# A change to a kernel

A Trainium2 kernel in Tile. Each change is traced through the code before it is run; then its result is given, and at the end why.

## The inputs

From the reference program:

~~~python
D_MODEL = 1024
BATCH = 1
SEQ = 1024
DEPTH = 2
CHUNK = 64
Q_BLOCK = 128
ATTN_WIDTH = D_MODEL // 2
RWKV_WIDTH = D_MODEL - ATTN_WIDTH
ATTN_HEADS = 4
ATTN_HEAD_DIM = ATTN_WIDTH // (2 * ATTN_HEADS)
ROT_DIM = ATTN_HEAD_DIM // 4
ROPE_THETA = 500000.0
SUBLN_EPS = 1e-5
RWKV_HEAD_SIZE = 64
RWKV_HEADS = RWKV_WIDTH // RWKV_HEAD_SIZE
W_LORA = max(32, int(round(1.8 * RWKV_WIDTH ** 0.5 / 32)) * 32)
A_LORA = max(32, int(round(1.8 * RWKV_WIDTH ** 0.5 / 32)) * 32)
G_LORA = max(32, int(round(0.6 * RWKV_WIDTH ** 0.8 / 32)) * 32)
GN_EPS = 64e-5
RWKV_IN = 3 * RWKV_WIDTH + W_LORA + A_LORA + G_LORA
IN_W = 3 * ATTN_WIDTH + RWKV_IN
N_EXPERT_GROUPS = 4
EXPERTS_PER_GROUP = 8
N_EXPERTS = N_EXPERT_GROUPS * EXPERTS_PER_GROUP
TOP_K = 2
D_EXPERT = D_MODEL // 4
ROW_BLOCK = 128
NORM_EPS = 1e-6
kernel_name = "hymba_diffattn_rwkv7_hmoe_adaln"
~~~

The reference program's inputs, by name, type and shape:

~~~text
x: float32 [1, 1024, 1024]
c: float32 [1, 1024]
positions: int32 [1, 1024]
ada_w: float32 [2, 1024, 6144]
ada_b: float32 [2, 6144]
norm1_g: float32 [2, 1024]
norm2_g: float32 [2, 1024]
w_in: float32 [2, 1024, 3232]
w_out: float32 [2, 1024, 1024]
attn_lambda: float32 [2, 4, 64]
attn_subln_g: float32 [2, 128]
rwkv_shift_mu: float32 [2, 1696]
rwkv_w0: float32 [2, 512]
rwkv_w_up: float32 [2, 32, 512]
rwkv_a0: float32 [2, 512]
rwkv_a_up: float32 [2, 32, 512]
rwkv_g_up: float32 [2, 96, 512]
rwkv_k_k: float32 [2, 512]
rwkv_k_a: float32 [2, 512]
rwkv_r_k: float32 [2, 8, 64]
rwkv_lnx_g: float32 [2, 512]
rwkv_lnx_b: float32 [2, 512]
moe_w_group: float32 [2, 1024, 4]
moe_b_group: float32 [2, 4]
moe_w_router: float32 [2, 1024, 32]
moe_b_router: float32 [2, 32]
moe_w_gate: float32 [2, 32, 1024, 256]
moe_w_up: float32 [2, 32, 1024, 256]
moe_w_down: float32 [2, 32, 256, 1024]
final_g: float32 [1024]
~~~

## The kernel

This version passes the check below. Parts that the changes do not touch are left out, as marked.

~~~python
import itertools
import math
from contextlib import ExitStack
import numpy as np
import concourse.bass as bass
import concourse.tile as tile
from concourse import mybir
from concourse._compat import with_exitstack
F32 = mybir.dt.float32
F32R = mybir.dt.float32r
BF16 = mybir.dt.bfloat16
I32 = mybir.dt.int32
AF = mybir.ActivationFunctionType
OP = mybir.AluOpType
AX = mybir.AxisListType
PSUM = bass.MemoryType.PSUM
DRAM = bass.MemoryType.DRAM
T = 1024
D = 1024
NT = 8
NK = 8
L = 2
IN_W = 3232
RW0 = 1536
# ... lines 25 to 32 left out
class Trunk:
# ... lines 34 to 37 left out
    def pool(self, **kw):
        if kw.get("space") is not DRAM:
            kw["reuse_waits"] = "tile"
        return self.tc.tile_pool(**kw)
# ... lines 42 to 49 left out
        for _ in range(3):
# ... lines 51 to 90 left out
    def rotary_tables(self, work):
# ... lines 92 to 129 left out
        nc.vector.tensor_copy(self.cos[:, :, 1, :], self.cos[:, :, 0, :])
        nc.vector.tensor_scalar(self.sin[:, :, 0, :], self.sin[:, :, 1, :], -1.0, None, op0=OP.mult)
# ... lines 132 to 138 stand in the diff
        nc.vector.tensor_copy(cc, pt)
        th = work.tile([128, 8], F32, name="c_th")
# ... lines 141 to 144 left out
        nc.vector.tensor_copy(self.crep, cc[:, :, None].to_broadcast([128, 8, 32]))
        for l in range(L):
            self.mrow[l] = self.dram.tile([12, 4, 128], F32, name=f"mrow{l}")
            self.mv[l] = self.cst.tile([128, 16], F32, name=f"mv{l}")
    def modulation(self, l, blocks, wpool, work, psum, nk):
        nc, a = self.nc, self.a
        for b in blocks:
            ws = []
            for q in range(8 // nk):
                w = wpool.tile([128, nk, 512], F32, name="ada_w", tag="ada_w")
# ... lines 155 to 177 stand in the diff
    def params(self, l, work, psum):
        nc, a = self.nc, self.a
        rows = work.tile([42, 128], F32, name="prow", tag="prow")
        q = nc.scalar
        def put(r0, n, src):
            q.dma_start(rows[r0:r0 + n], src.rearrange("(t p) -> t p", p=128))
        mu = a["rwkv_shift_mu"][l]
        put(0, 8, a["norm1_g"][l])
        put(8, 12, mu[0:1536])
        q.dma_start(rows[20:21, 0:96], mu[1600:1696].unsqueeze(0))
        q.dma_start(rows[20:21, 96:128], mu[1536:1568].unsqueeze(0))
        for j in range(4):
            q.dma_start(rows[21:22, 32 * j:32 * j + 32], mu[1568:1600].unsqueeze(0))
        put(22, 4, a["rwkv_w0"][l])
        put(26, 4, a["rwkv_a0"][l])
        put(30, 4, a["rwkv_k_k"][l])
        put(34, 4, a["rwkv_k_a"][l])
        q.dma_start(rows[38:42], a["rwkv_r_k"][l].rearrange("(t h) n -> t (h n)", h=2))
        ps = psum.tile([128, 42], F32, name="prow_ps", tag="aa")
        nc.tensor.transpose(ps, rows, self.ident[0:42, 0:42])
        c = self.cst
        pv = c.tile([128, 42], F32, name=f"pv{l}")
        nc.vector.tensor_copy(pv, ps)
        om = c.tile([128, 14], F32, name=f"omu{l}")
        nc.vector.tensor_scalar(om, pv[:, 8:22], -1.0, 1.0, op0=OP.mult, op1=OP.add)
        hb = c.tile([128, 8], F32, name=f"hbias{l}")
        nc.vector.tensor_scalar(hb, pv[:, 22:30], 0.5, None, op0=OP.mult)
        ka = c.tile([128, 8], F32, name=f"ka{l}")
        nc.vector.tensor_scalar(ka[:, 0:4], pv[:, 34:38], -1.0, 1.0, op0=OP.mult, op1=OP.add)
        nc.vector.tensor_scalar(ka[:, 4:8], pv[:, 34:38], -1.0, None, op0=OP.mult)
        self.pv[l] = (pv, om, hb, ka)
    def use_params(self, l):
        pv, om, hb, ka = self.pv[l]
# ... lines 211 to 214 left out
    def norm1(self, l, tile_of, work, psum):
        nc = self.nc
        self.hh = [self.big.tile([128, T], F32R, name=f"hh{k}", tag=f"hh{k}") for k in range(NK)]
        self.hl = [self.big.tile([128, T], F32R, name=f"hl{k}", tag=f"hl{k}") for k in range(NK)]
        self.hd = self.dram.tile([8, 128, 2, NK, 128], F32, name=f"hd{l}")
        g1 = work.tile([128, 8], F32, name="g1")
        for g in range(2):
            xs = []
            for i in range(4):
# ... lines 224 to 230 left out
                if i % 2:
                    rs = self.rsqrt(work, ss, 2, NORM_EPS, 1.0 / D, "n1")
                    for q, x in enumerate(pair):
                        y = work.tile([128, D], F32, name="n1_y", tag="n1_y", bufs=4)
                        nc.vector.tensor_scalar(y, x, rs[:, q:q + 1], None, op0=OP.mult)
                        xs.append(y)
            if g == 0:
                nc.vector.scalar_tensor_tensor(g1, self.mv[l][:, 8:16], 1.0, self.pv[l][0][:, 0:8], op0=OP.add, op1=OP.mult)
            for k in range(NK):
                pt = psum.tile([128, 4, 128], F32, name="n1_t", tag="aa")
                for i in range(4):
                    nc.tensor.transpose(pt[:, i, :], xs[i][:, k * 128:(k + 1) * 128], self.ident)
                tmp = work.tile([128, 512], F32, name="n1_tmp", tag="n1_tmp", bufs=2)
# ... lines 244 to 254 stand in the diff
        for off, src in srcs:
            m = src.shape[1]
            (queue or nc.sync).dma_start(raw[:, :, off:off + m], src[128 * k0:128 * (k0 + nk)].rearrange("(k p) n -> p k n", p=128))
        hi = wp.tile([128, nk, n], F32R, name=f"{tag}_hi", tag=f"{tag}_hi", bufs=bufs)
        lo = wp.tile([128, nk, n], F32R, name=f"{tag}_lo", tag=f"{tag}_lo", bufs=bufs)
        nc.vector.tensor_copy(hi, raw)
        (lo_eng or nc.gpsimd).tensor_tensor(lo, raw, hi.bitcast(F32), op=OP.subtract)
        return hi, lo
    def proj_cm(self, w, psum):
        nc = self.nc
        hi, lo = w
        ps = psum.tile([128, T], F32, name="pj", tag="pj")
        for s in range(2):
            sl = slice(512 * s, 512 * s + 512)
            for k in range(NK):
                nc.tensor.matmul(ps[:, sl], hi[:, k, :], self.hh[k][:, sl], start=(k == 0), stop=False)
                nc.tensor.matmul(ps[:, sl], hi[:, k, :], self.hl[k][:, sl], start=False, stop=False)
                nc.tensor.matmul(ps[:, sl], lo[:, k, :], self.hh[k][:, sl], start=False, stop=(k == NK - 1))
        return ps
    def shift_mix(self, dst, ps, m, rows=128):
        nc = self.nc
# ... lines 276 to 294 stand in the diff
            self.sg = self.lay.tile([128, T], F32, name="sg", tag="sg")
# ... lines 296 to 303 stand in the diff
                for i in range(2):
                    for j, h in enumerate((self.hh, self.hl)):
                        for q in range(4):
                            nc.tensor.matmul(p2[32 * q:32 * q + 32, sl], wl2[:, 2 * q + i, :], h[2 * q + i][:, sl].bitcast(F32),
                                             start=(i == 0 and j == 0), stop=(i == 1 and j == 1), tile_position=(0, 32 * q))
            l2 = ep.tile([128, T], F32, name="l2")
            self.shift_mix(l2, p2, 13)
            w_up = ep.tile([128, 512], F32, name="w_up")
            nc.scalar.dma_start(w_up[96:128], a["rwkv_w_up"][l])
# ... lines 313 to 322 stand in the diff
            self.spill = []
            self.bsum = self.lay.tile([128, 4, 8, 2], F32, name="bsum", tag="bsum")
            for hp in range(4):
                krv(hp)
                sp = {n: self.dram.tile(sh, F32, name=f"sp_{n}{hp}", tag=f"sp_{n}{hp}_{l}") for n, sh in (
                    ("z", [128, 3, 2, 8, 128]), ("av", [128, 2, 8, 128]), ("dr", [128, 2, 16, 64]))}
                self.spill.append(sp)
# ... lines 330 to 336 stand in the diff
    def rwkv_half(self, l, hp, half, rp, ep, psum, krv, l1, l2, w_up, a_up, sp):
        nc = self.nc
        H = 512
        tk = slice(H * half, H * half + H)
        c8 = slice(8 * half, 8 * half + 8)
        def tl(name, shape=None, pool=rp):
            return pool.tile(shape or [128, H], F32, name=name, tag=name)
# ... lines 344 to 347 left out
        arv, bkb, rk = tl("arv", [128, 4, 8, 64]), tl("bkb", [128, 2, 8, 64]), tl("rk")
# ... lines 349 to 363 left out
        nc.scalar.activation(th, zw, AF.Tanh, bias=self.hw0[:, hp:hp + 1], scale=0.5)
        nc.scalar.activation(ta, za, AF.Tanh, bias=self.ha0[:, hp:hp + 1], scale=0.5)
        nc.vector.tensor_scalar(th, th, 1.0, None, op0=OP.add)
        nc.vector.tensor_tensor_scan(u, self.smul.rearrange("p c t -> p (c t)"), th, 0.0, op0=OP.mult, op1=OP.add)
        nc.scalar.activation(P, u, AF.Exp, scale=-0.5 * DECAY)
        nc.scalar.activation(u, u, AF.Exp, scale=0.5 * DECAY)
# ... lines 370 to 399 left out
        for src, dst in ((bkb, z[:, 0]), (arv[:, 2:4], avt)):
            for j in range(2):
                x = src[:, j].rearrange("p c t -> p (c t)")
                ps = psum.tile([128, 4, 128], F32, name="tp", tag="aa")
                for i in range(4):
                    nc.tensor.transpose(ps[:, i, :], x[:, 128 * i:128 * i + 128], self.ident)
                nc.scalar.copy(dst[:, j], ps)
        nc.scalar.dma_start(sp["z"][:, :, :, c4], z)
        nc.scalar.dma_start(sp["av"][:, :, c4], avt)
        bs = psum.tile([128, 4, 2], F32, name="bs", tag="aa")
# ... lines 410 to 416 stand in the diff
            for q in range(2):
                for par in range(2):
                    for blk in range(2):
                        p0 = 64 * q + 32 * par + 16 * blk
                        r0 = 64 * par + 32 * blk
                        yield 2 * b + q, blk, slice(p0, p0 + 16), slice(r0, r0 + 32)
        for hp, blk, ps, rs in blocks():
            nc.sync.dma_start(nt[ps], self.spill[hp]["z"][rs, 2, 0].rearrange("j i (h c) -> (i h) j c", h=2)[:, :, 32 * blk:32 * blk + 32])
        tt = work.tile([128, 32, 32], F32, name="sv_t", tag=tags[1])
        nc.gpsimd.memset(tt, 0.0)
        ttd = tt.rearrange("p a b -> p (a b)")[:, 0:1024:33]
        nc.vector.memset(ttd, 1.0)
# ... lines 429 to 437 stand in the diff
            nc.sync.dma_start(dst[:, rs, 32 * blk:32 * blk + 32], tt[ps])
            if blk == 0:
                nc.sync.dma_start(dst[:, rs, 32:64], tmp[ps])
    def clear_tinv(self, work):
        nc = self.nc
        z = work.tile([32, 16, 32], F32, name="zero")
        nc.gpsimd.memset(z, 0.0)
        self.tinv = [self.dram.tile([128, 8, 2, 64], F32, name=f"tinv{hp}") for hp in range(4)]
        for hp in range(4):
            for par in range(2):
                r0 = 64 * par + 32
                nc.gpsimd.dma_start(self.tinv[hp].rearrange("m i h c -> m (i h) c")[r0:r0 + 32, :, 0:32], z)
# ... lines 450 to 464 left out
    def rwkv_front(self, t, pool, psum):
        nc = self.nc
        aa, e, zz, dr, tt = t["aa"], t["e"], t["zz"], t["dr"], t["tt"]
        tu = tt.rearrange("p i h c -> p (i h) c")
        lo = [slice(64 * p, 64 * p + 32) for p in range(2)]
# ... lines 470 to 476 left out
        ps = psum.tile([128, 8, 32], F32, name="rb_q", tag="rb")
# ... lines 478 to 483 left out
        ps = psum.tile([128, 8, 64], F32, name="rb_x", tag="rb")
# ... lines 485 to 489 left out
        ps = psum.tile([128, 8, 32], F32, name="rb_t", tag="rb")
# ... lines 491 to 528 left out
    def rwkv_back(self, hp, half, t, pool, psum):
# ... lines 530 to 551 left out
        ps = psum.tile([128, 4, 128], F32, name="rb_y", tag="rb")
# ... lines 553 to 575 left out
        nc.vector.tensor_tensor(y3, y3, rs.unsqueeze(2).to_broadcast([128, 8, 64]), op=OP.mult)
# ... lines 577 to 584 left out
        ps = psum.tile([128, 4, 128], F32, name="rb_gt", tag="rb")
        for i in range(4):
            tl = 4 * half + i
# ... lines 588 to 613 left out
    def attn_consts(self, l, work, tmp):
        nc, a = self.nc, self.a
        li = lambda_init_of(l)
        tmp = tmp.tile([128, T], F32, name="lam_v", tag="at_wt", bufs=1)
# ... lines 618 to 622 left out
        nc.vector.tensor_reduce(sm.unsqueeze(2), pr, axis=AX.X, op=OP.add)
# ... lines 624 to 630 left out
    def qkv(self, l, h, pool, small, keep, psum):
        nc = self.nc
        w_in = self.a["w_in"][l]
# ... lines 634 to 640 left out
        for t in range(NT):
# ... lines 642 to 647 left out
            for k in range(NK):
                hi, lo = w[k // 2]
# ... lines 650 to 661 left out
            xs = small.tile([128, 4, 4, 16], F32, name="xs", tag="xs")
# ... lines 663 to 684 left out
    def attn_scores(self, h, t, pool, psum, hs):
        nc = self.nc
        n = 128 * t + 128
        qs, ks, kl, _ = self.stacks[h]
        mx = pool.tile([128, 2, 2], F32, name="at_mx", tag="at_mx")
        p = []
        ck = [(c, min(c + 512, n)) for c in range(0, n, 512)]
        for m in range(2):
# ... lines 693 to 706 left out
            for j, (c, e) in enumerate(ck):
                nc.scalar.activation(pm[:, c:e], pss[j][:, 0:e - c], AF.Exp, bias=mx[:, m, 0:1], scale=0.125,
                                     accum_out=hs["s"][:, j, t, m:m + 1])
            p.append(pm)
        return p
    def attn_apply(self, h, t, p, pool, psum, hs):
# ... lines 713 to 720 left out
        wt = pool.tile([128, T], F32, name="at_wt", tag="at_wt", bufs=1)
# ... lines 722 to 761 left out
    def late_params(self, l, work):
        nc, a = self.nc, self.a
        self.lnx = work.tile([128, 2, 512], F32, name="lnx", tag="lnx")
        nc.scalar.dma_start(self.lnx[:, 0, :], a["rwkv_lnx_g"][l].partition_broadcast(128))
# ... lines 766 to 775 stand in the diff
            bc = s.enter_context(self.pool(name="bcO", bufs=1, side=side))
            w = {}
# ... lines 778 to 797 stand in the diff
                mt = tp.tile([128, D], F32, name="mt", tag="mt")
                nc.sync.dma_start(mt, self.ad[:, t, :])
                pt = psum.tile([128, 8, 128], F32, name="mT_ps", tag="mT")
                for k in range(NK):
                    nc.tensor.transpose(pt[:, k, :], mt[:, 128 * k:128 * k + 128], self.ident)
                hi = tp.tile([128, 8, 128], F32R, name="mT_hi", tag="mT_hi")
                lo = tp.tile([128, 8, 128], F32R, name="mT_lo", tag="mT_lo")
                nc.scalar.copy(hi, pt)
                nc.vector.tensor_tensor(lo, pt, hi.bitcast(F32), op=OP.subtract)
                st[t] = (hi, lo)
            def product(t):
                hi, lo = st[t]
# ... lines 810 to 818 left out
            def finish(t):
                po = st.pop(t)
                xm = self.xm[:, t, :]
                junk = tp.tile([128, D], F32, name="n2_j", tag="n2_j", bufs=1)
                nc.vector.tensor_tensor(junk, po, gt1, op=OP.mult)
                nc.vector.tensor_add(xm, xm, junk)
                ss = tp.tile([128, 1], F32, name="n2_ss", tag="n2_ss")
                nc.scalar.activation(junk, xm, AF.Square, accum_out=ss)
# ... lines 827 to 834 stand in the diff
                    pt = psum.tile([128, 4, 128], F32, name="h2T_ps", tag="h2T")
                    for k in range(4):
                        nc.tensor.transpose(pt[:, k, :], h2[:, 512 * g + 128 * k:512 * g + 128 * k + 128], self.ident)
                    nc.scalar.copy(h2T[:, 4 * g:4 * g + 4, :], pt)
                for k in range(NK):
# ... lines 840 to 855 stand in the diff
            self.ovf = pool.tile([1, 16], I32, name="ovf")
            self.route_tables(self.R["tab"], slice(0, 32), tp)
    def route_init(self, keep):
        nc = self.nc
        def tl(name, shape, dt=F32):
            return keep.tile(shape, dt, name="r_" + name)
        R = self.R = {n: tl(n, sh) for n, sh in (
            ("rev", [128, 32]), ("io", [128, 128]), ("ones", [128, 128]), ("code", [128, 8, 2]), ("oh", [128, 8, 2, 32]),
            ("acc", [128, 9, 32]), ("rk", [128, 8, 2]), ("wt", [128, 8, 2]), ("tab", [128, 64]))}
        nc.gpsimd.iota(R["rev"], pattern=[[-1, 32]], base=32, channel_multiplier=0, allow_small_or_imprecise_dtypes=True)
        nc.gpsimd.iota(R["io"], pattern=[[1, 128]], base=0, channel_multiplier=0, allow_small_or_imprecise_dtypes=True)
        nc.gpsimd.memset(R["ones"], 1.0)
        nc.gpsimd.iota(R["code"], pattern=[[256, 8], [1, 2]], base=1, channel_multiplier=2, allow_small_or_imprecise_dtypes=True)
        nc.vector.memset(R["acc"][:, 0], 0.0)
# ... lines 870 to 924 stand in the diff
        n = dst.stop - dst.start
        em = w.tile([128, n], F32, name="r_em", tag=f"r_em{n}")
        nc.vector.tensor_scalar(em, tab[:, 0:n], 0.0, 8192.0, op0=OP.is_equal, op1=OP.mult)
# ... lines 928 to 930 left out
    def route_overflow(self, w, psum):
        nc, R = self.nc, self.R
        def tl(name, shape, dt=F32):
            return w.tile(shape, dt, name="ro_" + name)
        io, ones = R["io"], R["ones"]
        cnt = psum.tile([128, 32], F32, name="r_cnt", tag="ro")
        nc.tensor.matmul(cnt, ones, R["acc"][:, 8, :], start=True, stop=True)
# ... lines 938 to 958 left out
        tmp = tl("tmp", [128, 16, 32])
        os2 = tl("os2", [128, 16, 1])
        oh = R["oh"].rearrange("p t c e -> p (t c) e")
        nc.vector.tensor_tensor(tmp, oh, os_[:, None, :].to_broadcast([128, 16, 32]), op=OP.mult)
        nc.vector.tensor_reduce(os2, tmp, axis=AX.X, op=OP.add)
        rk = R["rk"].rearrange("p t c -> p (t c)").unsqueeze(2)
# ... lines 965 to 981 left out
        pv = psum.tile([128, 32], F32, name="ro_pv", tag="ro")
# ... lines 983 to 987 left out
    def weight_tiles(self, wp):
        return wp.tile([128, NK, 512], F32, name="w_gu", tag="w_gu"), wp.tile([128, 2, D], F32, name="w_d", tag="w_d")
    def expert_weights(self, l, e, tiles):
        nc = self.nc
        ix = e if isinstance(e, int) else bass.ds(e, 1)
        def src(n):
            w = self.a[n][l, ix]
            return (w if isinstance(e, int) else w[0]).rearrange("(k p) n -> p k n", p=128)
        g, d = tiles
        nc.sync.dma_start(g[:, :, 0:256], src("moe_w_gate"))
        nc.sync.dma_start(g[:, :, 256:512], src("moe_w_up"))
        nc.sync.dma_start(d, src("moe_w_down"))
        return tiles
    def moe(self, l, wp, w0, side, psum):
        nc, tc = self.nc, self.tc
        with ExitStack() as s:
# ... lines 1004 to 1029 left out
            def down(e, w, th):
# ... lines 1031 to 1040 left out
                yo = xp.tile([128, D], F32, name="yo", tag="yo")
                nc.vector.scalar_tensor_tensor(yo, po, self.wsl[:, e:e + 1], gt2, op0=OP.mult, op1=OP.mult)
                st = nc.gpsimd.indirect_dma_start(out=self.yd, out_offset=bass.IndirectOffsetOnAxis(ap=self.idx_s[:, e:e + 1], axis=0),
                                                  in_=yo, in_offset=None, bounds_check=2 * T - 1, oob_is_err=False)
                for o in scat:
                    tc.declare_no_dep(st.ins, o.ins, reason="every slot holds another row")
                scat.append(st)
            prev = None
# ... lines 1049 to 1055 stand in the diff
                if prev is not None:
                    down(*prev)
                prev = (e, w, th)
                if e == 2:
                    self.route_overflow(xp, psum)
            def overflow(b):
# ... lines 1062 to 1068 stand in the diff
            with ExitStack() as ifs:
                for b in range(15):
                    ifs.enter_context(tc.If(n > b))
                    if b + 1 < 15:
                        overflow(b + 1)
                    down(32 + b, ow[b % 2], up(32 + b, ow[b % 2]))
    def sum_of(self, t, pool):
        nc = self.nc
        y = pool.tile([128, 2, D], F32, name="cy", tag="cy", bufs=4)
        nc.sync.dma_start(y, self.yd.rearrange("(t c) d -> t c d", c=2)[128 * t:128 * t + 128])
        xm = self.xm[:, t, :]
        nc.gpsimd.tensor_tensor(y[:, 0, :], y[:, 0, :], y[:, 1, :], op=OP.add)
        nc.vector.tensor_add(xm, xm, y[:, 0, :])
        return xm
    def final(self, pool):
        nc = self.nc
        fg = pool.tile([128, D], F32, name="fg", bufs=1)
        nc.scalar.dma_start(fg, self.a["final_g"].partition_broadcast(128))
        for t in range(NT):
            xm = self.sum_of(t, pool)
            o = pool.tile([128, D], F32, name="f_o", tag="f_o", bufs=3)
            ss = pool.tile([128, 1], F32, name="f_ss", tag="f_ss", bufs=2)
            nc.scalar.activation(o, xm, AF.Square, accum_out=ss)
# ... lines 1092 to 1097 stand in the diff
        self.use_params(l)
        self.h2d = self.dram.tile([T, D], F32, name=f"h2d{l}")
        self.yd = self.dram.tile([2 * T, D], F32, name=f"yd{l}")
        self.ad = self.dram.tile([128, 8, D], F32, name=f"ad{l}")
        psum = self.psum
        with ExitStack() as s:
            more = iter(())
# ... lines 1105 to 1111 stand in the diff
                    next(more, None)
            self.rwkv_a(l, psum, here, beside)
            for _ in more:
                pass
        self.stack.close()
        self.mix(l, here, there)
        sx = ExitStack()
        mx = sx.enter_context(self.pool(name=f"xm{l}", bufs=1, side=here))
        self.xm = mx.tile([128, 8, D], F32, name="xm")
# ... lines 1121 to 1143 stand in the diff
            self.final(s.enter_context(self.pool(name="fin", bufs=1)))
        if l == 0:
            self.dump("x1", self.xm)
        sx.close()
    def mix(self, l, here, there):
        with ExitStack() as s:
            ps_rw = s.enter_context(self.pool(name=f"psR{l}", bufs=2, space=PSUM))
            psum = s.enter_context(self.pool(name=f"psB{l}", bufs=2, space=PSUM))
            qp = s.enter_context(self.pool(name=f"qkv{l}", bufs=1, side=there))
            qsm = s.enter_context(self.pool(name=f"qsm{l}", bufs=1, side=there))
            stk = [s.enter_context(self.pool(name=f"stk{l}{i}", bufs=1, side=there)) for i in range(2)]
            atp = s.enter_context(self.pool(name=f"at{l}", bufs=2, side=here))
            work = s.enter_context(self.pool(name=f"b{l}", bufs=1, side=here))
            self.stacks, self.at_state, self.pend = {}, {}, None
# ... lines 1158 to 1164 stand in the diff
            rw = self.rwkv_b(l, work, ps_rw)
            def beside(n):
                for _ in range(n):
                    next(rw, None)
            plan = [(qkv[0], 6, None)] + [(qkv[h], 8, self.attention(l, h - 1, atp, psum)) for h in range(1, 4)]
            for i, (q, nq, at) in enumerate(plan):
                for _ in range(nq):
# ... lines 1172 to 1175 left out
                if i == 0:
                    next(sv, None)
            for _ in self.attention(l, 3, atp, psum):
                beside(self.RW_STEPS[4])
            for _ in rw:
                pass
    def start(self, l, side, tile_of, before=None):
# ... lines 1183 to 1188 stand in the diff
                before()
            self.norm1(l, tile_of, self.norm_pool, self.psum)
    def build(self):
        ctx, nc = self.ctx, self.nc
        self.cst = ctx.enter_context(self.pool(name="cst", bufs=1))
        self.lay = ctx.enter_context(self.pool(name="lay", bufs=1))
        self.dram = ctx.enter_context(self.pool(name="dram", bufs=1, space=DRAM))
        self.mrow, self.mv, self.pv, xs = {}, {}, {}, []
        def before():
# ... lines 1198 to 1214 stand in the diff
            x_src = self.layer(l, x_src)
_INS = ["x", "c", "positions", "ada_w", "ada_b", "norm1_g", "norm2_g", "w_in", "w_out", "attn_lambda", "attn_subln_g",
        "rwkv_shift_mu", "rwkv_w0", "rwkv_w_up", "rwkv_a0", "rwkv_a_up", "rwkv_g_up", "rwkv_k_k", "rwkv_k_a", "rwkv_r_k",
        "rwkv_lnx_g", "rwkv_lnx_b", "moe_w_group", "moe_b_group", "moe_w_router", "moe_b_router", "moe_w_gate", "moe_w_up",
        "moe_w_down", "final_g"]
@with_exitstack
def trunk_kernel(ctx: ExitStack, tc, ins, out):
# ... lines 1222 to 1236 left out
~~~

## The check

Each version is built for the chip and then run in the instruction-level simulator with its race detector on. The run must end, and the outputs must be finite and agree with the reference within bounds. A version can fail by a data race, a semaphore race, a deadlock, NaN or inf, wrong values, a read of memory that it has not written, or a refusal by the build. The simulator fills memory that was never written with NaN and refuses most reads of bytes that still belong to an earlier tile. Tile gives a tile its slot at its first write; tiles of one tag take their slots in the order in which the code first writes them, while other ready work may be reordered; a deadlock over slots is found when the kernel is built.

## Change 1, to the kernel above

~~~diff
--- before.py
+++ after.py
@@ -132,7 +132,7 @@
     def conditioning(self, work, psum):
         nc, a = self.nc, self.a
         crow = work.tile([8, 128], F32, name="crow")
-        nc.scalar.dma_start(crow, a["c"][0].rearrange("(k p) -> k p", p=128))
+        nc.sync.dma_start(crow, a["c"][0].rearrange("(k p) -> k p", p=128))
         pt = psum.tile([128, 8], F32, name="c_ps", tag="aa")
         nc.tensor.transpose(pt, crow, self.ident[0:8, 0:8])
         cc = work.tile([128, 8], F32, name="c_cm")
@@ -155,23 +155,24 @@
                 src = a["ada_w"][l][128 * nk * q:128 * nk * (q + 1), b * 512:(b + 1) * 512]
                 nc.sync.dma_start(w, src.rearrange("(k p) n -> p k n", p=128))
                 ws.append(w)
-            bias = work.tile([128, 128], F32, name="ada_bias", tag="ada_bias", bufs=2)
-            src = a["ada_b"][l][512 * b:512 * b + 512].rearrange("(j n) -> j n", n=128)
-            for j in range(4):
-                nc.scalar.dma_start(bias[32 * j:32 * j + 32], src[j].partition_broadcast(32))
+            if b % 4 == 0:
+                bias = work.tile([128, 4, 128], F32, name="ada_bias", tag="ada_bias")
+                src = a["ada_b"][l][512 * b:512 * b + 2048].rearrange("(b j n) -> j b n", j=4, n=128)
+                for j in range(4):
+                    nc.scalar.dma_start(bias[32 * j:32 * j + 32], src[j].partition_broadcast(32))
             ps = psum.tile([128, 128], F32, name="ada_ps", tag="aa")
             for k in range(8):
                 for j in range(4):
                     nc.tensor.matmul(ps[32 * j:32 * j + 32, :], self.crep[:, k, :], ws[k // nk][:, k % nk, j * 128:(j + 1) * 128],
                                      start=(k == 0), stop=(k == 7), tile_position=(0, 32 * j))
             mE = work.tile([128, 128], F32, name="modE", tag="modE", bufs=2)
-            nc.vector.tensor_add(mE, ps, bias)
-            for j in range(4):
-                nc.scalar.dma_start(self.mrow[l][b, j].unsqueeze(0), mE[32 * j:32 * j + 1])
+            nc.vector.tensor_add(mE, ps, bias[:, b % 4, :])
             if b < 4:
                 pt = psum.tile([128, 128], F32, name="ada_t", tag="aa")
                 nc.tensor.transpose(pt, mE, self.ident)
                 nc.vector.tensor_copy(self.mv[l][:, 4 * b:4 * b + 4], pt[:, 0:128:32])
+            else:
+                nc.scalar.dma_start(self.mrow[l][b], mE.rearrange("(j r) n -> j r n", r=32)[:, 0, :])
             yield
     def mod_row(self, l, j):
         return self.mrow[l].rearrange("b j n -> (b j n)")[1024 * j:1024 * j + 1024]
@@ -244,11 +245,14 @@
                 nc.scalar.activation(tmp, pt.rearrange("p a b -> p (a b)"), AF.Identity,
                                      bias=self.mv[l][:, k:k + 1], scale=g1[:, k:k + 1])
                 hi, lo = self.hh[k][:, 512 * g:512 * g + 512], self.hl[k][:, 512 * g:512 * g + 512]
-                nc.vector.tensor_copy(hi, tmp)
+                (nc.scalar.copy if k % 2 else nc.vector.tensor_copy)(hi, tmp)
                 nc.vector.tensor_tensor(lo, tmp, hi.bitcast(F32), op=OP.subtract)
-                for j, x in enumerate((hi, lo)):
-                    nc.sync.dma_start(self.hd[4 * g:4 * g + 4, :, j, k, :].rearrange("t p n -> p t n"),
-                                      x.bitcast(F32).rearrange("p (t n) -> p t n", n=128))
+    def store_h(self):
+        for g in range(2):
+            for k in range(NK):
+                for j, x in enumerate((self.hh[k], self.hl[k])):
+                    self.nc.scalar.dma_start(self.hd[4 * g:4 * g + 4, :, j, k, :].rearrange("t p n -> p t n"),
+                                           x[:, 512 * g:512 * g + 512].bitcast(F32).rearrange("p (t n) -> p t n", n=128))
     def split_w(self, wp, srcs, n, tag, lo_eng=None, k0=0, nk=NK, bufs=None, raws=2, queue=None):
         nc = self.nc
         raw = wp.tile([128, nk, n], F32, name=f"{tag}_raw", tag=f"{tag}_raw", bufs=raws)
@@ -276,19 +280,29 @@
         nc.scalar.activation(dst, ps[0:rows], AF.Identity, bias=0.0, scale=self.omu[0:rows, m:m + 1])
         nc.vector.scalar_tensor_tensor(dst[:, 1:T], ps[0:rows, 0:T - 1], self.mu[0:rows, m:m + 1], dst[:, 1:T],
                                        op0=OP.mult, op1=OP.add)
+    def first_weights(self, l, stack, side):
+        w_in = self.a["w_in"][l]
+        wp = stack.enter_context(self.pool(name=f"wA{l}", bufs=2, side=side))
+        wl1 = self.split_w(wp, [(0, w_in[:, 3136:3232]), (96, w_in[:, 3072:3104])], 128, "wa")
+        wl2 = wp.tile([128, NK, 32], F32, name="wa2", bufs=1)
+        self.nc.sync.dma_start(wl2, w_in[:, 3104:3136].rearrange("(k p) n -> p k n", p=128))
+        wk = self.split_w(wp, [(0, w_in[:, RW0 + 512:RW0 + 640])], 128, "wa")
+        self.wA = wp, wl1, wl2, wk
     def rwkv_a(self, l, psum, side, beside):
         nc, a = self.nc, self.a
         w_in = a["w_in"][l]
         with ExitStack() as s:
             rp = s.enter_context(self.pool(name="rA", bufs=1, side=side))
             ep = s.enter_context(self.pool(name="eA", bufs=1, side=side))
-            wp = s.enter_context(self.pool(name="wA", bufs=2, side=side))
+            if self.wA is None:
+                self.first_weights(l, s, side)
+            wp, wl1, wl2, wk = self.wA
+            self.wA = None
             self.scan_constants(rp)
             def wtile(c0):
                 w = self.split_w(wp, [(0, w_in[:, c0:c0 + 128])], 128, "wa")
                 beside(2)
                 return w
-            wl1 = self.split_w(wp, [(0, w_in[:, 3136:3232]), (96, w_in[:, 3072:3104])], 128, "wa")
             p1 = self.proj_cm(wl1, psum)
             l1 = ep.tile([128, T], F32, name="l1")
             self.shift_mix(l1, p1, 12)
@@ -296,8 +310,6 @@
             nc.scalar.activation(self.sg[0:96], l1[0:96], AF.Tanh, scale=0.5)
             nc.vector.tensor_scalar(self.sg[0:96], self.sg[0:96], 0.5, 0.5, op0=OP.mult, op1=OP.add)
             nc.scalar.activation(l1[96:128], l1[96:128], AF.Tanh)
-            wl2 = wp.tile([128, NK, 32], F32, name="wa2", bufs=1)
-            nc.sync.dma_start(wl2, w_in[:, 3104:3136].rearrange("(k p) n -> p k n", p=128))
             p2 = psum.tile([128, T], F32, name="pj2", tag="pj")
             for s_ in range(2):
                 sl = slice(512 * s_, 512 * s_ + 512)
@@ -313,10 +325,11 @@
             a_up = ep.tile([128, 512], F32, name="a_up")
             for q in range(4):
                 nc.scalar.dma_start(a_up[32 * q:32 * q + 32], a["rwkv_a_up"][l])
+            self.store_h()
             proj = {}
             def krv(hp):
                 for i, (c0, m) in enumerate(((512, 4), (0, 0), (1024, 8))):
-                    ps = self.proj_cm(wtile(RW0 + c0 + 128 * hp), psum)
+                    ps = self.proj_cm(wk if hp == i == 0 else wtile(RW0 + c0 + 128 * hp), psum)
                     x = rp.tile([128, T], F32, name=("kT", "rT", "vT")[i], bufs=1)
                     self.shift_mix(x, ps, m + hp)
                     proj[hp, i] = x
@@ -330,7 +343,7 @@
                 for half in range(2):
                     self.rwkv_half(l, hp, half, rp, ep, psum, [proj[hp, i] for i in range(3)], l1, l2, w_up, a_up, sp)
                 if hp == 1:
-                    sv = self.solve(l, 0, ep, ("sv_n", "sv_t", "sv_m"))
+                    sv = self.solve(l, 0, ep, ("sv_n", "sv_t", "sv_m"), nc.gpsimd)
                     next(sv)
                 if hp == 2:
                     next(sv, None)
@@ -410,7 +423,7 @@
         for t in range(4):
             nc.tensor.matmul(bs[:, t, :], rk[:, 128 * t:128 * t + 128], self.ind2, start=True, stop=True)
         nc.vector.tensor_copy(self.bsum[:, hp, c4], bs)
-    def solve(self, l, b, work, tags):
+    def solve(self, l, b, work, tags, eng):
         nc = self.nc
         nt = work.tile([128, 32, 32], F32, name="sv_n", tag=tags[0])
         def blocks():
@@ -429,9 +442,9 @@
         tmp = work.tile([128, 32, 32], F32, name="sv_m", tag=tags[2], bufs=1)
         for i in range(1, 32):
             t3 = tmp.rearrange("p a b -> p (a b)")[:, 0:i * i].rearrange("p (m j) -> p m j", j=i)
-            nc.vector.tensor_tensor(t3, tt[:, 0:i, 0:i], nt[:, 0:i, i].unsqueeze(1).to_broadcast([128, i, i]), op=OP.mult)
-            nc.vector.tensor_reduce(tt[:, 0:i, i:i + 1], t3, axis=AX.X, op=OP.add)
-        nc.vector.tensor_copy(tmp, tt.rearrange("p m i -> p i m"))
+            eng.tensor_tensor(t3, tt[:, 0:i, 0:i], nt[:, 0:i, i].unsqueeze(1).to_broadcast([128, i, i]), op=OP.mult)
+            eng.tensor_reduce(tt[:, 0:i, i:i + 1], t3, axis=AX.X, op=OP.add)
+        eng.tensor_copy(tmp, tt.rearrange("p m i -> p i m"))
         yield
         for hp, blk, ps, rs in blocks():
             dst = self.tinv[hp].rearrange("m i h c -> (i h) m c")
@@ -766,10 +779,9 @@
         nc.scalar.dma_start(self.lnx[:, 1, :], a["rwkv_lnx_b"][l].partition_broadcast(128))
         self.g_up = work.tile([96, 512], F32, name="g_up", tag="g_up")
         nc.scalar.dma_start(self.g_up, a["rwkv_g_up"][l])
-    def out_proj(self, l, x_src, pool, psum, side, wside):
+    def out_proj(self, l, x_src, pool, psum, side, wside, early):
         nc, a = self.nc, self.a
         w_out = a["w_out"][l]
-        ws = s = None
         with ExitStack() as s:
             wp = s.enter_context(self.pool(name="wO", bufs=8, side=wside))
             tp = s.enter_context(self.pool(name="tO", bufs=2, side=side))
@@ -778,20 +790,18 @@
             for half in range(2):
                 for q in range(4):
                     w[half, q] = self.split_w(wp, [(0, w_out[:, 512 * half:512 * half + 512])], 512, "wo", k0=2 * q, nk=2)
-            def mod_bc(j, name):
-                m = bc.tile([128, D], F32, name=name)
-                nc.scalar.dma_start(m, self.mod_row(l, j).partition_broadcast(128))
-                return m
-            gt1, sh2, g2 = mod_bc(2, "gt1"), mod_bc(3, "sh2"), mod_bc(4, "g2")
-            n2 = tp.tile([128, D], F32, name="n2g", tag="n2_j", bufs=1)
-            nc.scalar.dma_start(n2, a["norm2_g"][l].partition_broadcast(128))
-            nc.vector.scalar_tensor_tensor(g2, g2, 1.0, n2, op0=OP.add, op1=OP.mult)
-            wr = bc.tile([128, NK, 36], F32, name="wr")
-            nc.scalar.dma_start(wr[:, :, 0:4], a["moe_w_group"][l].rearrange("(k p) n -> p k n", p=128))
-            nc.scalar.dma_start(wr[:, :, 4:36], a["moe_w_router"][l].rearrange("(k p) n -> p k n", p=128))
-            br = bc.tile([128, 36], F32, name="br")
-            nc.scalar.dma_start(br[:, 0:4], a["moe_b_group"][l].partition_broadcast(128))
-            nc.scalar.dma_start(br[:, 4:36], a["moe_b_router"][l].partition_broadcast(128))
+            gt1, sh2, g2 = (bc.tile([128, D], F32, name=n) for n in ("gt1", "sh2", "g2"))
+            wr, br = bc.tile([128, NK, 36], F32, name="wr"), bc.tile([128, 36], F32, name="br")
+            def vectors():
+                for m, j in ((gt1, 2), (g2, 4), (sh2, 3)):
+                    nc.sync.dma_start(m, self.mod_row(l, j).partition_broadcast(128))
+                n2 = tp.tile([128, D], F32, name="n2g", tag="n2_j", bufs=1)
+                nc.sync.dma_start(n2, a["norm2_g"][l].partition_broadcast(128))
+                nc.vector.scalar_tensor_tensor(g2, g2, 1.0, n2, op0=OP.add, op1=OP.mult)
+                nc.sync.dma_start(wr[:, :, 0:4], a["moe_w_group"][l].rearrange("(k p) n -> p k n", p=128))
+                nc.sync.dma_start(wr[:, :, 4:36], a["moe_w_router"][l].rearrange("(k p) n -> p k n", p=128))
+                nc.sync.dma_start(br[:, 0:4], a["moe_b_group"][l].partition_broadcast(128))
+                nc.sync.dma_start(br[:, 4:36], a["moe_b_router"][l].partition_broadcast(128))
             st = {}
             def begin(t):
                 nc.sync.dma_start(self.xm[:, t, :], x_src(t))
@@ -827,8 +837,8 @@
                 rs = self.rsqrt(tp, ss, 1, NORM_EPS, 1.0 / D, "n2")
                 h2 = tp.tile([128, D], F32, name="h2", tag="h2")
                 nc.vector.scalar_tensor_tensor(h2, xm, rs, g2, op0=OP.mult, op1=OP.mult)
-                nc.gpsimd.tensor_tensor(h2, h2, sh2, op=OP.add)
-                nc.sync.dma_start(self.h2d[128 * t:128 * t + 128, :], h2)
+                (nc.vector if t == NT - 1 else nc.gpsimd).tensor_tensor(h2, h2, sh2, op=OP.add)
+                nc.gpsimd.dma_start(self.h2d[128 * t:128 * t + 128, :], h2)
                 pl = psum.tile([128, 36], F32, name="pl", tag="pl")
                 h2T = tp.tile([128, 8, 128], F32, name="h2T", tag="h2T")
                 for g in range(2):
@@ -840,16 +850,22 @@
                     nc.tensor.matmul(pl, h2T[:, k, :], wr[:, k, :], start=(k == 0), stop=(k == NK - 1))
                 nc.vector.tensor_add(self.lg[:, t, :], pl, br)
             self.route_init(pool)
-            for step in range(NT + 3):
+            for step in range(NT + 2):
                 if step < NT:
                     begin(step)
                 if 0 <= step - 1 < NT:
                     product(step - 1)
                 if 0 <= step - 2 < NT:
                     finish(step - 2)
-                    self.route_select(step - 2, tp)
-                if 0 <= step - 3:
-                    self.route_rank(step - 3, tp, psum)
+                    if step % 2:
+                        if step >= 5:
+                            self.route_rank(step - 5, tp, psum)
+                        self.route_select(step - 3, tp)
+                if step == 0:
+                    vectors()
+                if step == 1:
+                    early()
+            self.route_rank(6, tp, psum)
             self.idx_s = pool.tile([128, 48], I32, name="idx_s")
             self.idx_g = pool.tile([128, 48], I32, name="idx_g")
             self.wsl = pool.tile([128, 48], F32, name="wsl")
@@ -870,55 +886,64 @@
         nc.vector.memset(R["tab"], 0.0)
     def route_select(self, t, w):
         nc, R = self.nc, self.R
+        tt = slice(t, t + 2)
         def tl(name, n):
-            return w.tile([128, n], F32, name="r_" + name, tag="r_" + name, bufs=2)
+            return w.tile([128, 2, n], F32, name="r_" + name, tag="r_" + name, bufs=1)
+        def bc(x, n):
+            return x.to_broadcast([128, 2, n])
         def first_max(x, n, m, e, name):
             q = tl(name + "_q", 1)
             nc.vector.tensor_reduce(m, x, axis=AX.X, op=OP.max)
-            nc.vector.scalar_tensor_tensor(e, x, m, R["rev"][:, 32 - n:32], op0=OP.is_equal, op1=OP.mult)
+            nc.vector.tensor_tensor(e, x, bc(m, n), op=OP.is_equal)
+            nc.vector.tensor_tensor(e, e, R["rev"][:, None, 32 - n:32].to_broadcast([128, 2, n]), op=OP.mult)
             nc.vector.tensor_reduce(q, e, axis=AX.X, op=OP.max)
-            nc.vector.tensor_scalar(e, e, q, None, op0=OP.is_equal)
-        gl, el = self.lg[:, t, 0:4], self.lg[:, t, 4:36]
-        m = tl("m", 8)
-        gm, v1, v2, gs, ngm, nv1, ex, den = (m[:, i:i + 1] for i in range(8))
+            nc.vector.tensor_tensor(e, e, bc(q, n), op=OP.is_equal)
+        gl, el = self.lg[:, tt, 0:4], self.lg[:, tt, 4:36]
+        gm, v1, v2, gs, ex, den = (tl(n, 1) for n in ("gm", "v1", "v2", "gs", "ex", "den"))
         gsel, ge, lm = tl("gsel", 4), tl("ge", 4), tl("lm", 32)
         first_max(gl, 4, gm, gsel, "g")
-        nc.vector.tensor_scalar(ngm, gm, -1.0, None, op0=OP.mult)
-        nc.scalar.activation(ge, gl, AF.Exp, bias=ngm, accum_out=gs)
+        nc.vector.tensor_tensor(ge, gl, bc(gm, 4), op=OP.subtract)
+        nc.scalar.activation(ge, ge, AF.Exp)
         nc.vector.tensor_scalar(gsel, gsel, 1e30, -1e30, op0=OP.mult, op1=OP.add)
-        nc.vector.tensor_tensor(lm.rearrange("p (g e) -> p g e", g=4), el.rearrange("p (g e) -> p g e", g=4),
-                                gsel.unsqueeze(2).to_broadcast([128, 4, 8]), op=OP.add)
-        oh1, oh2 = R["oh"][:, t, 0, :], R["oh"][:, t, 1, :]
+        nc.vector.tensor_tensor(lm.rearrange("p t (g e) -> p t g e", g=4), el.rearrange("p t (g e) -> p t g e", g=4),
+                                gsel.unsqueeze(3).to_broadcast([128, 2, 4, 8]), op=OP.add)
+        oh1, oh2 = R["oh"][:, tt, 0, :], R["oh"][:, tt, 1, :]
         first_max(lm, 32, v1, oh1, "e1")
         nc.vector.scalar_tensor_tensor(lm, oh1, -2e30, lm, op0=OP.mult, op1=OP.add)
         first_max(lm, 32, v2, oh2, "e2")
-        nc.vector.tensor_scalar(nv1, v1, -1.0, None, op0=OP.mult)
-        nc.scalar.activation(ex, v2, AF.Exp, bias=nv1)
-        nc.vector.tensor_scalar(den, ex, 1.0, gs, op0=OP.add, op1=OP.mult)
+        nc.vector.tensor_sub(ex, v2, v1)
+        nc.scalar.activation(ex, ex, AF.Exp)
+        nc.vector.tensor_reduce(gs, ge, axis=AX.X, op=OP.add)
+        nc.vector.scalar_tensor_tensor(den, ex, 1.0, gs, op0=OP.add, op1=OP.mult)
         wt = R["wt"]
         nc.vector.reciprocal(den, den)
-        nc.vector.tensor_scalar(wt[:, t, 0:1], den, 0.5, None, op0=OP.mult)
-        nc.vector.tensor_scalar(wt[:, t, 1:2], wt[:, t, 0:1], ex, None, op0=OP.mult)
+        nc.vector.tensor_scalar(wt[:, tt, 0:1], den, 0.5, None, op0=OP.mult)
+        nc.vector.tensor_mul(wt[:, tt, 1:2], wt[:, tt, 0:1], ex)
     def route_rank(self, t, w, psum):
         nc, R = self.nc, self.R
-        oh = w.tile([128, 32], F32, name="r_sum", tag="r_sum", bufs=2)
-        nc.vector.tensor_add(oh, R["oh"][:, t, 0, :], R["oh"][:, t, 1, :])
-        pc = psum.tile([128, 32], F32, name="r_pc", tag="pl")
+        tt = slice(t, t + 2)
+        oh = w.tile([128, 2, 32], F32, name="r_sum", tag="r_sum", bufs=2)
+        nc.vector.tensor_add(oh, R["oh"][:, tt, 0, :], R["oh"][:, tt, 1, :])
+        for i in range(2):
+            nc.vector.tensor_add(R["acc"][:, t + i + 1], R["acc"][:, t + i], oh[:, i])
+        pc = psum.tile([128, 2, 32], F32, name="r_pc", tag="pl")
         nc.tensor.matmul(pc, self.ups, oh, start=True, stop=False)
-        nc.tensor.matmul(pc, R["ones"], R["acc"][:, t, :], start=False, stop=True)
-        nc.vector.tensor_add(R["acc"][:, t + 1], R["acc"][:, t], oh)
-        tmp = w.tile([128, 2, 32], F32, name="r_tmp", tag="r_tmp", bufs=2)
-        nc.vector.tensor_tensor(tmp, R["oh"][:, t], pc[:, None, :].to_broadcast([128, 2, 32]), op=OP.mult)
-        nc.vector.tensor_reduce(R["rk"][:, t, :].unsqueeze(2), tmp, axis=AX.X, op=OP.add)
-        ohr = w.tile([128, 2, 128], F32, name="r_ohr", tag="r_ohr", bufs=2)
-        rhs = w.tile([128, 2, 64], F32, name="r_rhs", tag="r_rhs", bufs=2)
-        for c in range(2):
-            nc.vector.tensor_scalar(ohr[:, c, :], R["io"], R["rk"][:, t, c:c + 1], None, op0=OP.is_equal)
-            nc.vector.tensor_scalar(rhs[:, c, 0:32], R["oh"][:, t, c, :], R["code"][:, t, c:c + 1], None, op0=OP.mult)
-            nc.vector.tensor_scalar(rhs[:, c, 32:64], R["oh"][:, t, c, :], R["wt"][:, t, c:c + 1], None, op0=OP.mult)
+        nc.tensor.matmul(pc, R["ones"], R["acc"][:, tt, :], start=False, stop=True)
+        tmp = w.tile([128, 2, 2, 32], F32, name="r_tmp", tag="r_tmp", bufs=1)
+        nc.vector.tensor_tensor(tmp, R["oh"][:, tt], pc.unsqueeze(2).to_broadcast([128, 2, 2, 32]), op=OP.mult)
+        nc.vector.tensor_reduce(R["rk"][:, tt, :].unsqueeze(3), tmp, axis=AX.X, op=OP.add)
+        ohr = w.tile([128, 2, 2, 128], F32, name="r_ohr", tag="r_ohr", bufs=1)
+        rhs = w.tile([128, 2, 2, 64], F32, name="r_rhs", tag="r_rhs", bufs=1)
+        for i in range(2):
+            for c in range(2):
+                nc.vector.tensor_scalar(ohr[:, i, c, :], R["io"], R["rk"][:, t + i, c:c + 1], None, op0=OP.is_equal)
+        for j, n in enumerate(("code", "wt")):
+            nc.vector.tensor_tensor(rhs[:, :, :, 32 * j:32 * j + 32], R["oh"][:, tt],
+                                    R[n][:, tt].unsqueeze(3).to_broadcast([128, 2, 2, 32]), op=OP.mult)
         pv = psum.tile([128, 64], F32, name="r_pv", tag="pl")
-        for c in range(2):
-            nc.tensor.matmul(pv, ohr[:, c, :], rhs[:, c, :], start=(c == 0), stop=(c == 1))
+        for i in range(2):
+            for c in range(2):
+                nc.tensor.matmul(pv, ohr[:, i, c, :], rhs[:, i, c, :], start=(i + c == 0), stop=(i + c == 2))
         nc.vector.tensor_add(R["tab"], R["tab"], pv)
     def route_tables(self, tab, dst, w):
         nc = self.nc
@@ -1049,7 +1074,9 @@
             gather(0)
             gather(1)
             for e in range(32):
-                w = w0[e] if e < len(w0) else self.expert_weights(l, e, self.weight_tiles(wp))
+                if e >= len(w0):
+                    w0.append(self.expert_weights(l, e, w0[0] if e % 4 == 0 else self.weight_tiles(wp)))
+                w = w0[e]
                 if e + 2 < 32:
                     gather(e + 2)
                 th = up(e, w)
@@ -1062,7 +1089,7 @@
                 eb = nc.sync.value_load(self.ovf[0:1, b + 1:b + 2], min_val=0, max_val=31)
                 self.expert_weights(l, eb, ow[b % 2])
                 gather(32 + b)
-            ow = [self.weight_tiles(wp) for _ in range(2)]
+            ow = [w0[0], self.weight_tiles(wp)]
             overflow(0)
             down(*prev)
             n = nc.values_load(self.ovf[0:1, 0:1], min_val=0, max_val=15)
@@ -1092,6 +1119,14 @@
             rs = self.rsqrt(pool, ss, 1, NORM_EPS, 1.0 / D, "fin")
             nc.vector.scalar_tensor_tensor(o, xm, rs, fg, op0=OP.mult, op1=OP.mult)
             nc.scalar.dma_start(self.out[0, 128 * t:128 * t + 128, :], o)
+    def tables(self, work, psum):
+        self.clear_tinv(work)
+        yield
+        self.rotary_tables(work)
+        yield
+        for l in range(1, L):
+            self.params(l, work, psum)
+            yield
     def layer(self, l, x_src):
         nc = self.nc
         here, there = (("left", "right"), ("right", "left"))[l % 2]
@@ -1105,7 +1140,7 @@
             if l == 0:
                 wpool = s.enter_context(self.pool(name="adaw", bufs=3, side=here))
                 work = s.enter_context(self.pool(name="adax", bufs=1, side=here))
-                more = itertools.chain(self.modulation(0, range(4, 12), wpool, work, psum, 2),
+                more = itertools.chain(self.tables(work, psum), self.modulation(0, range(4, 12), wpool, work, psum, 2),
                                        *(self.modulation(j, range(12), wpool, work, psum, 2) for j in range(1, L)))
             def beside(n):
                 for _ in range(n):
@@ -1121,23 +1156,25 @@
         self.lg = mx.tile([128, 8, 36], F32, name="lg")
         if l == 0 and "mixed" in self.dbg:
             nc.sync.dma_start(self.dbg["mixed"], self.ad)
+        se = ExitStack()
+        w0 = [self.weight_tiles(se.enter_context(self.pool(name=f"wF{l}", bufs=1, side=here)))]
         with ExitStack() as s:
             psum = s.enter_context(self.pool(name=f"psC{l}", bufs=1, space=PSUM))
-            self.out_proj(l, x_src, mx, psum, here, there)
+            self.out_proj(l, x_src, mx, psum, here, there, lambda: self.expert_weights(l, 0, w0[0]))
         if l == 0:
             self.dump("xm", self.xm)
         with ExitStack() as s:
             psum = s.enter_context(self.pool(name=f"psE{l}", bufs=1, space=PSUM))
-            wp = s.enter_context(self.pool(name=f"wE{l}", bufs=4, side=here))
-            w0 = [self.expert_weights(l, e, self.weight_tiles(wp)) for e in range(4)]
+            wp = s.enter_context(self.pool(name=f"wE{l}", bufs=3, side=there))
+            w0 += [self.expert_weights(l, e, self.weight_tiles(wp)) for e in range(1, 4)]
             self.moe(l, wp, w0, here, psum)
+        se.close()
         if l + 1 < self.layers:
             x1d = self.dram.tile([T, D], F32, name=f"x1d{l}")
             def tile_of(t):
-                x = self.sum_of(t, self.norm_pool)
-                nc.scalar.dma_start(x1d[128 * t:128 * t + 128, :], x)
-                return x
+                return self.sum_of(t, self.norm_pool)
             self.start(l + 1, there, tile_of)
+            nc.gpsimd.dma_start(x1d.rearrange("(t p) d -> p t d", p=128), self.xm)
             sx.close()
             return lambda t: x1d[128 * t:128 * t + 128, :]
         with ExitStack() as s:
@@ -1158,7 +1195,7 @@
             qkv = [self.qkv(l, h, qp, qsm, stk[h % 2], psum) for h in range(4)]
             for _ in range(2):
                 next(qkv[0])
-            sv = self.solve(l, 1, atp, ("at_p0", "at_p1", "at_wt"))
+            sv = self.solve(l, 1, atp, ("at_p0", "at_p1", "at_wt"), self.nc.vector)
             next(sv)
             self.late_params(l, work)
             self.attn_consts(l, work, atp)
@@ -1183,6 +1220,9 @@
         self.stack = ExitStack()
         self.big = self.stack.enter_context(self.pool(name=f"big{l}", bufs=1, side=side))
         self.psum = self.stack.enter_context(self.pool(name=f"psA{l}", bufs=2, space=PSUM))
+        self.wA = None
+        if l > 0:
+            self.first_weights(l, self.stack, side)
         with ExitStack() as s:
             self.norm_pool = s.enter_context(self.pool(name=f"n1{l}", bufs=1, side=side))
             if before is not None:
@@ -1198,17 +1238,15 @@
             work = self.norm_pool
             self.constants()
             self.conditioning(work, self.psum)
+            self.params(0, work, self.psum)
             with ExitStack() as s:
-                wpool = s.enter_context(self.pool(name="ada0", bufs=3))
+                wpool = s.enter_context(self.pool(name="ada0", bufs=4))
                 for i, _ in enumerate(self.modulation(0, range(4), wpool, work, self.psum, 4)):
-                    for t in (2 * i, 2 * i + 1):
-                        x = work.tile([128, D], F32, name=f"x{t}")
-                        nc.sync.dma_start(x, self.a["x"][0, 128 * t:128 * t + 128, :])
-                        xs.append(x)
-            for l in range(L):
-                self.params(l, work, self.psum)
-            self.clear_tinv(work)
-            self.rotary_tables(work)
+                    if i % 2:
+                        for t in range(2 * i - 2, 2 * i + 2):
+                            x = work.tile([128, D], F32, name=f"x{t}")
+                            nc.sync.dma_start(x, self.a["x"][0, 128 * t:128 * t + 128, :])
+                            xs.append(x)
         self.start(0, "left", lambda t: xs[t], before)
         x_src = lambda t: self.a["x"][0, 128 * t:128 * t + 128, :]
         for l in range(self.layers):
~~~

### Trace

1. The hunks in order.
- `conditioning`: the `crow` load moves to `nc.sync`.
- `modulation`: `bias` becomes [128,4,128], loaded when `b % 4 == 0`. `mrow` is stored only for `b >= 4`, in one DMA.
- `norm1`: the `hi` copy alternates between ScalarE and VectorE. The `hd` stores move to a new `store_h`.
- `first_weights`: pool `wA{l}` and tiles `wl1`, `wl2`, `wk` are made early, and `rwkv_a` takes them from `self.wA`.
- `solve` gains `eng`. The call in `rwkv_a` passes `nc.gpsimd`, the call in `mix` passes `nc.vector`.
- `out_proj`: loads are gathered in `vectors()`, `early()` loads expert 0, the `h2d` store goes to GpSimd, and routing runs on pairs of tiles.
- `route_select` and `route_rank` work on `tt = slice(t, t + 2)`, with PSUM tag `pl`.
- `moe`: `w0[0]` is reused for every fourth expert and for `ow[0]`. Pool `wE` has 3 bufs, new pool `wF` has 1.
- `tables`: `clear_tinv`, `rotary_tables` and `params(1)` move into `more`.
- The `x1d` store becomes one GpSimd DMA of `self.xm`. In `build`, `params(0)` comes earlier, `ada0` has 4 bufs and the x loads are regrouped.

2. `modulation`, bias. The calls use `range(4)`, `range(4, 12)` and `range(12)`, whose first b is 0, 4 and 0, so `bias` is bound before its first use. For b = 8 the source is `ada_b[4096:6144]`, which ends at 12 × 512 = 6144. `src[j]` is [4,128], broadcast to [32,4,128], the shape of `bias[32j:32j+32]`. For b = 5 the read `bias[:, 1, :]` on partitions 32j holds `ada_b[2048 + 512 + 128j ...]`, the old value. With one slot, the load at b = 8 waits for the add at b = 7, which the code issues earlier.

3. `modulation`, `mrow`. Are blocks 0 to 3 of `mrow` read by anyone? `mod_row(l, j)` covers `[1024j, 1024j + 1024)`, that is blocks 2j and 2j + 1. The printed readers use j = 2, 3, 4, so blocks 4 to 9, all written. The source of `gt2` is left out. The new source pattern takes partitions 0, 32, 64, 96 through dim 0, and its later dim stays inside the row.

4. `store_h` reads `hh` and `hl` after `norm1` has written both halves g = 0, 1. It is issued in `rwkv_a`, before `self.stack.close()` and before `mix`. The readers of `hd` in `qkv` are left out, but `qkv` is only called from `mix`, later in the code.

5. `first_weights`. Tag `wa_hi` has 2 slots: `wl1` takes one, `wk` the other. The first `wtile` (hp = 0, i = 1) needs the slot of `wl1`, whose last reader is `proj_cm(wl1, psum)`, issued earlier and not dependent on it. `wk` covers `RW0 + 512:RW0 + 640`, equal to `RW0 + c0 + 128 * hp` for c0 = 512, hp = 0. One `beside(2)` is lost, and `for _ in more` drains the rest. No slot cycle arises here.

6. `solve` on GpSimd, the first call. With `eng = nc.gpsimd` the loop and the copy after it run three kinds of instruction:
- `eng.tensor_tensor(t3, tt[:, 0:i, 0:i], nt[...].to_broadcast(...))`: SBUF operands only, an elementwise multiply, which GpSimd can run.
- `eng.tensor_reduce(tt[:, 0:i, i:i + 1], t3, axis=AX.X, op=OP.add)`.
- `eng.tensor_copy(tmp, tt.rearrange(...))`: an SBUF copy.
At i = 1 the reduce takes `t3` [128,1,1] to [128,1,1]. At i = 16 it takes [128,16,16] to [128,16,1], and at i = 31 [128,31,31] to [128,31,1]. All 128 partitions are kept and the innermost free dim is summed. Is that reduce legal on GpSimd? The Trainium skill, page "GPSIMD Engine Reference", assigns a reduce along the free dim to VectorE `tensor_reduce` and gives GpSimd the reduce along the partition dim, the only `tensor_reduce` it measures on that engine. Every other `tensor_reduce` with `AX.X` among the printed lines is on `nc.vector`. The instruction asked for here is a free-axis reduce on the engine whose reduce runs across partitions. It is traced at `next(sv)` for hp = 1 of layer 0, at i = 1, during the build, and a refusal of the axis is expected there.

7. The step loop of `out_proj`, NT + 2 = 10 steps. `finish(step - 2)` runs for steps 2 to 9. Step 3: `route_select(0)` after `finish(0)`, `finish(1)`. Step 5: `route_rank(0)`, `route_select(2)`. Step 7: `route_rank(2)`, `route_select(4)`. Step 9: `route_rank(4)`, `route_select(6)` after `finish(7)`. Then `route_rank(6)`. Each pair of `lg` is written before it is read. `vectors()` at step 0 precedes the first use of `gt1`, `g2`, `wr` at step 2. `n2` shares the single slot `n2_j` with `junk`, and its one reader is the `g2` update, which needs only the loads.

8. `route_rank`. `acc[t+1]` and `acc[t+2]` are formed first. The matmul reads `acc[:, t:t+2]`: `acc[t]` for tile t and `acc[t+1]` for tile t + 1, the counts of earlier tiles as before. At t = 6 it writes `acc[7]`, `acc[8]`, and `route_overflow` reads `acc[:, 8]`. `pc` is 64 fp32 columns, inside one bank, one group with one start. For `pv`, `start=(i + c == 0)` holds only at (0,0) and `stop=(i + c == 2)` only at (1,1). `pc` is read into `tmp` before `pv` is written, so the one `pl` slot passes on in code order.

9. `moe`. For e = 4, `expert_weights` overwrites `w0[0]`. `down` of expert 0 was issued at e = 1, so the overwrite follows its reads. Experts 1, 2, 3 fill the 3 `wE` slots, e = 5 takes the slot of expert 1 (down at e = 2). At the end 29, 30, 31 hold the slots. `ow[0] = w0[0]` last served expert 28, whose `down` was issued at e = 29. `ow[1]` is first written inside the first `If` and needs the slot of expert 29, released after e = 30.

10. Space. A weight pair is 8 × 512 × 4 + 2 × 1024 × 4 = 24576 bytes per partition. `wF` adds this during `out_proj`, beside `wO` and `xm` (32 KiB). For layer 1, `wA1` is open during `norm1` while `xm` is alive. Several tile sizes are left out, so the totals cannot be formed. An overflow would also be a refusal by the build.

11. `tables`. `clear_tinv` runs at the first `beside(2)`, hp = 0, before `solve` stores into `tinv` at hp = 2. `rotary_tables` runs there too, before `mix`. `params(1)` writes `pv[1]` before `start(1)`. `params(0)` precedes `norm1(0)`. In `build`, i = 1 loads x0 to x3 and i = 3 loads x4 to x7. The `x1d` store reads `xm` after all eight `sum_of` updates and before `sx.close()`.

12. Weighing. The index, slot and ordering questions of steps 2 to 5, 7 to 9 and 11 close on printed lines. The free-axis `tensor_reduce` on GpSimd in step 6 is met while the kernel is traced, on every schedule, before any simulation. The open space question of step 10 points to the same kind of failure. The forecast is a refusal by the build at the first `eng.tensor_reduce` of `solve(l, 0, ...)`.

Verdict before the run: the build refuses it (chance of passing: 6 in 100).

### Result

The version was refused by the build.

~~~text
AssertionError: assertion failed: (engine == EngineType::DVE &&
matches!(axis, AxisListType::X | AxisListType::XY | AxisListType::XYZ |
AxisListType::XYZW)) ||
(engine == EngineType::Pool &&
matches!(axis, AxisListType::C | AxisListType::XYZWC))
  line 1253, in build: x_src = self.layer(l, x_src)
  line 1148, in layer: self.rwkv_a(l, psum, here, beside)
  line 347, in rwkv_a: next(sv)
  line 446, in solve: eng.tensor_reduce(tt[:, 0:i, i:i + 1], t3, axis=AX.X, op=OP.add)
~~~

## Trying a fix

Step 6 found this fault. The assertion admits `AxisListType::X` only with `EngineType::DVE` and lets Pool reduce only along C or XYZWC; line 446 asks Pool for `axis=AX.X`, reached from `next(sv)` at line 347. Only this instruction has to return to VectorE.

~~~diff
--- before.py
+++ after.py
@@ -444,5 +444,5 @@
             t3 = tmp.rearrange("p a b -> p (a b)")[:, 0:i * i].rearrange("p (m j) -> p m j", j=i)
             eng.tensor_tensor(t3, tt[:, 0:i, 0:i], nt[:, 0:i, i].unsqueeze(1).to_broadcast([128, i, i]), op=OP.mult)
-            eng.tensor_reduce(tt[:, 0:i, i:i + 1], t3, axis=AX.X, op=OP.add)
+            nc.vector.tensor_reduce(tt[:, 0:i, i:i + 1], t3, axis=AX.X, op=OP.add)
         eng.tensor_copy(tmp, tt.rearrange("p m i -> p i m"))
         yield
~~~

`nc.vector` with `AX.X` is the pair the assertion admits, and the multiply and the copy stay on `eng`. The loop now alternates between GpSimd and VectorE over `tmp` and `tt`; Tile adds the waits and no tile is added, so no slot cycle arises. The first refusal may hide another one: the space totals of `wF` and `wA1` remain open, and the new routing has not yet been built. A pass is more likely than not. Chance of passing: 80 in 100.

The patched version passed the check.

The run confirms that the reduce was the only thing refused and that the rest of the change builds and passes together; no hunk was tested alone, and the patched version was not run on a chip. The patch cures the fault for the check. It gives up GpSimd for the 31 reduces of the first `solve` of each layer, which now alternate with its multiplies. Passing `nc.vector` in `rwkv_a` would also mend it, giving up the whole move.

## Why change 1 failed

The engine decides which axes `tensor_reduce` may take. The Trainium skill, page "GPSIMD Engine Reference", gives the reduce along the free dim to VectorE and the one along the partition dim to GpSimd; the build enforces the same split. Before the change the loop of `solve` wrote `nc.vector.tensor_reduce`, so no caller could send it elsewhere.

On a chip. The build refuses this version, so no program exists and nothing reaches a chip.

The trace in hindsight. Step 6 decided it and holds: it followed `eng = nc.gpsimd` into the `AX.X` reduce and placed the refusal at `next(sv)`, hp = 1 of layer 0.

Steps 3 (`gt2`), 4 (the readers of `hd`) and 10 (tile sizes) rested on left-out lines. Step 12 is therefore false where it says that the questions of steps 2 to 5 all close on printed lines: the source of `gt2` and the readers of `hd` are not printed. The first refusal came before `mix`, `out_proj` and `moe` were traced, so it settled none of them. The patched version passed with those hunks unchanged: the space of step 10 suffices, and the check found no fault in what steps 3 and 4 left open. The open space question, which step 12 weighed towards a refusal, pointed to no second fault.

To carry over. When a helper's engine becomes a parameter and a call passes `nc.gpsimd`, check every instruction issued through it against that engine: `tensor_reduce` with `AX.X` builds on VectorE only, and GpSimd takes axis C or XYZWC.
